# A change to a kernel

A Trainium2 kernel in Tile for eight cores. Each change is traced through the code before it is run; then its result is given, and at the end why.

## The inputs

From the reference program:

~~~python
D_MODEL = 1024
BATCH = 1
SEQ = 1024
DEPTH = 1
DEC_BATCH = 1
DEC_SEQ = 512
PAST_LEN = 128
PLE_DIM = 256
ATTN_WIDTH = D_MODEL // 2
LRU_WIDTH = D_MODEL - ATTN_WIDTH
N_HEADS = 8
HEAD_V = ATTN_WIDTH // N_HEADS
HEAD_QK = HEAD_V // 2
ATTN_SCALE = HEAD_QK ** -0.5
Q_BLOCK = 128
N_BUCKETS = 32
MAX_DIST = 128
LRU_BLOCKS = 8
LRU_BW = LRU_WIDTH // LRU_BLOCKS
LRU_C = 8.0
CONV_W = 4
CONV_LEFT = 2
IN_COLS = 4 * ATTN_WIDTH + 2 * LRU_WIDTH
EPS = 1e-6
kernel_name = "hybrid_diffattn_rglru_encoder"
_drawn_inputs = setup_float32
def setup_float32(seed: int = 0) -> dict:
    key = jax.random.key(0)
    ks = jax.random.split(key, 32)
    f32 = jnp.float32
    nrm = lambda k, s, sc: jax.random.normal(k, s, f32) * sc
    a0 = jax.random.uniform(ks[20], (DEPTH, 2, LRU_WIDTH), f32, 0.9, 0.999)
    s0 = a0 ** (1.0 / LRU_C)
    lru_lambda = jnp.log(s0) - jnp.log1p(-s0)
    return {
        "x_prompt": nrm(ks[0], (BATCH, SEQ, D_MODEL), 1.0),
        "x_sample": nrm(ks[1], (DEC_BATCH, DEC_SEQ, D_MODEL), 1.0),
        "p_prompt": nrm(ks[2], (DEPTH, BATCH, SEQ, PLE_DIM), 1.0),
        "p_sample": nrm(ks[3], (DEPTH, DEC_BATCH, DEC_SEQ, PLE_DIM), 1.0),
        "g_norm": 1.0 + nrm(ks[4], (DEPTH, D_MODEL), 0.02),
        "w_in": nrm(ks[5], (DEPTH, D_MODEL, IN_COLS), D_MODEL ** -0.5),
        "q_norm": 1.0 + nrm(ks[6], (DEPTH, HEAD_QK), 0.02),
        "k_norm": 1.0 + nrm(ks[7], (DEPTH, HEAD_QK), 0.02),
        "lam_q1": nrm(ks[8], (DEPTH, HEAD_QK), 0.1),
        "lam_k1": nrm(ks[9], (DEPTH, HEAD_QK), 0.1),
        "lam_q2": nrm(ks[10], (DEPTH, HEAD_QK), 0.1),
        "lam_k2": nrm(ks[11], (DEPTH, HEAD_QK), 0.1),
        "sub_norm": 1.0 + nrm(ks[12], (DEPTH, HEAD_V), 0.02),
        "rel_bias": nrm(ks[13], (N_BUCKETS, N_HEADS), 0.5),
        "conv_w": nrm(ks[14], (DEPTH, CONV_W, LRU_WIDTH), CONV_W ** -0.5),
        "conv_b": nrm(ks[15], (DEPTH, LRU_WIDTH), 0.01),
        "w_a": nrm(ks[16], (DEPTH, 2, LRU_BLOCKS, LRU_BW, LRU_BW), LRU_BW ** -0.5),
        "b_a": nrm(ks[17], (DEPTH, 2, LRU_WIDTH), 0.1),
        "w_x": nrm(ks[18], (DEPTH, 2, LRU_BLOCKS, LRU_BW, LRU_BW), LRU_BW ** -0.5),
        "b_x": nrm(ks[19], (DEPTH, 2, LRU_WIDTH), 0.1),
        "lru_lambda": lru_lambda,
        "w_out": nrm(ks[21], (DEPTH, ATTN_WIDTH + LRU_WIDTH, D_MODEL), (ATTN_WIDTH + LRU_WIDTH) ** -0.5),
        "w_ple": nrm(ks[22], (DEPTH, PLE_DIM, D_MODEL), PLE_DIM ** -0.5),
        "w_pg": nrm(ks[23], (DEPTH, D_MODEL, D_MODEL), D_MODEL ** -0.5),
        "g_ple": 1.0 + nrm(ks[24], (DEPTH, D_MODEL), 0.02),
    }
def setup_float32(seed=0):
    import zlib
    import numpy as np
    out = dict(_drawn_inputs(seed))
    spreads = {}
    factors = {'g_norm': 4.446,
     'q_norm': 8.0,
     'k_norm': 8.0,
     'lam_q1': 5.955,
     'lam_k1': 8.0,
     'lam_q2': 2.747,
     'lam_k2': 4.581,
     'sub_norm': 31.708,
     'b_a': 7.87,
     'b_x': 6.099,
     'g_ple': 34.016,
     'conv_b': 5.393}
    for name, (base, spread) in spreads.items():
        noise = np.random.default_rng([zlib.crc32(name.encode()), seed]).standard_normal(out[name].shape)
        drawn = base * np.exp(spread * noise) if base else spread * noise
        out[name] = __import__('jax').numpy.asarray(drawn.astype(out[name].dtype))
    for name, factor in factors.items():
        out[name] = (out[name] * factor).astype(out[name].dtype)
    return out
def setup_inputs():
    return {k: jnp.asarray(v).astype(jnp.bfloat16) for k, v in setup_float32(0).items()}
~~~

## The kernel

This version passes the check below.

~~~python
import numpy as np
import concourse.tile as tile
import concourse.bass as bass
from concourse import mybir
from concourse.libnrt import get_dma_mask_from_physical, logical_to_physical_core_id
from concourse.replica_groups import CoreAddress
F32 = mybir.dt.float32
BF = mybir.dt.bfloat16
F16 = mybir.dt.float16
F32R = mybir.dt.float32r
AF = mybir.ActivationFunctionType
ALU = mybir.AluOpType
AX = mybir.AxisListType
A8 = ("core_a", "core_b", "hbm")
EPS = 1e-6
LAM_INIT = 0.2
_HALF = [(0, 0, 0), (1, 1, 1), (2, 2, 2), (3, 3, 3), (4, 4, 4), (5, 5, 5), (6, 6, 6), (7, 7, 7),
         (8, 8, 11), (9, 12, 15), (10, 16, 22), (11, 23, 31), (12, 32, 45), (13, 46, 63), (14, 64, 90),
         (15, 91, 1024)]
ORDER = (
    "wqk gA2 gB2 hA2 hB2 gi2 gA0 rp2 sq2 R2 hA0 w24@P bk2 ri2 gB0 gi0 hB0 sq0 rp0 R0 nq2 kc2@D gA1 bk0 ri0 pa pd@P "
    "pb lg200 tt200 ex20 gB1 gi1 nq0 pc kc0@P hA1 hB1 sq1 rp1 R1 lg210 lg220 tt210 tt220 bk1 rt20 pA1 ri1 ex21 nq1 "
    "dg20@P pA2 pB1 xv1 ex22 rt21 dg21@A pB2 xv2 vt1 v11@A lg230 tt230 wt20 wc20@A vt2 v12@A lg100 cv2 yy2 pp pq@A "
    "kc1@P lg101 tt100 tt101 wt21 wc21@A lg110 ep1 eq1@A ep2 lg111 lg120 tt110 tt111 ex23 pA0 ex10 eq2@D rt22 "
    "dg22@A lg121 pB0 es2 xv0 gt2 w46@P ga2 rt10 dg10@P ep0 eq0@D ex11 tt120 qA2 qB2 cv1 yy1 gg2 th2 sg2 tt121 "
    "lg130 tt130 rt23 dg23@D cv0 yy0 gt1 ga1 gx1 vt0 lg131 tt131 wt22 wt23 ex12 pv20 pv21 gt0 ga0 gx0 rt11 dg11@D "
    "wc22@D v10@D pv22 wc23@D lg000 tt000 pv23 eo2 e22 e32 lg001 tt001 wt10 wt11 wc10@D wc11@D qA1 qB1 lg010 lg011 "
    "ex13 e42 at2 rt13 es1 gg1 dg13@D lg020 la qA0 qB0 tt010 mx2 rt12 dg12@P ex00 tt011 ex01 gg0 lb1 gx2 lm1@P pv10 "
    "pv11 wt12 wc12@A wt13 wc13@A th1 lb0 tt020 lm0@P rt00 dg00@P lg021 lg030 sc1 lo2 tt021 ex02 th0 pv12 pv13 eo1 "
    "rt01 dg01@P lx2 | sd2 sg1 lg031 wt00 wc00@A tt030 tt031 ex03 wt01 wc01@A rt02 dg02@D wt02 e21 fi2 fh2 fb2@A "
    "sc0 e31 e41 at1 rt03 dg03@D mx1 lo1 lx1 sd1 wt03 ft2 fc2@D pv00 pv01 fg2 wc02@D pv02 es0 wc03@A pv03 lo0 eo0 "
    "e20 sg0 lx0 fs2 fe2 fi1 fh1 e30 e40 at0 mx0 sd0 fq2 fu2@D fp2 fv2 fb1@A ft1 fc1@D fg1 fr2 fo2 st2 fs1 fe1 fq1 "
    "fi0 fh0 fb0@A ft0 fc0@D fp1 fv1 fr1 fu1@P fo1 st1 fg0 fs0 fe0 fq0 fp0 fu0@P fv0 fr0 fo0 st0 "
)
def input_shard_spec():
    return {
        "rel_bias": (None, A8),
        "conv_w": (None, None, A8),
        "conv_b": (None, A8),
        "w_a": (None, None, A8, None, None),
        "w_x": (None, None, A8, None, None),
        "b_a": (None, None, A8),
        "b_x": (None, None, A8),
        "lru_lambda": (None, None, A8),
    }
def _onehot():
    oh = np.zeros((32, 512), np.float16)
    for b, lo, hi in _HALF:
        for n in range(lo, min(hi, 256) + 1):
            if n <= 255:
                oh[b, 255 - n] = 1
            if n > 0:
                oh[16 + b, 255 + n] = 1
    return oh
def _consts():
    eye = np.eye(128, dtype=np.float16)
    sel = np.zeros((128, 256), np.float16)
    sel[15, 0:128] = 1
    sel[31, 128:256] = 1
    fw = np.zeros((128, 128), np.float16)
    bw = np.zeros((128, 128), np.float16)
    for p in range(64):
        fw[p, 64 + p] = bw[64 + p, 64 + p] = 1
    c16 = np.concatenate([eye, sel, fw, bw], 1)
    c32 = np.zeros((128, 260), np.float32)
    for p in range(128):
        c32[p, p % 64] = c32[p, 64 + p % 64] = 1
        c32[p, 128 + 32 * (p // 32):128 + 32 * (p // 32) + 32] = 1
    c32[:, 256] = [-32 ** -0.5 if (p // 32) % 2 == 0 else 1.0 for p in range(128)]
    c32[:, 257] = -0.5
    c32[:, 258] = EPS
    c32[:, 259] = EPS * EPS
    return c16, c32
def _rev(hi, n):
    lo = hi - n
    return slice(hi, lo if lo >= 0 else None, -1)
def kernel(tc, ins, outs):
    nc = tc.nc
    c16n, c32n = _consts()
    d16 = nc.inline_tensor(c16n, name="c16const")
    d32 = nc.inline_tensor(c32n, name="c32const")
    doh = nc.inline_tensor(_onehot(), name="ohconst")
    pid_s = nc.sync.partition_id()
    ET = mybir.EngineType
    with (
        tc.manual_schedule(engines={ET.Activation, ET.PE, ET.DVE, ET.Pool}),
        tc.sbuf_pool(name="cst", bufs=1) as cst,
        tc.sbuf_pool(name="wk", bufs=2) as wk,
        tc.psum_pool(name="big", bufs=3) as big,
        tc.psum_pool(name="sml", bufs=2) as sml,
        tc.tile_pool(name="dr", bufs=1, space=bass.MemoryType.DRAM) as dr,
    ):
        def tmp(name, dt=F32):
            return wk.tile([128, 512], dt, name=name, tag="f", bufs=5)
        def bank(name, shape=(128, 512), dt=F32):
            return sml.tile(list(shape), dt, name=name, tag="s")
        SEQ = {0: (0, 0), 1: (0, 512), 2: (1, 0)}
        xsrc = [ins["x_prompt"][0, 0:512, :], ins["x_prompt"][0, 512:1024, :], ins["x_sample"][0]]
        xT = [wk.tile([128, 8, 512], BF, name="xT", tag="m8", bufs=3) for _ in range(3)]
        wl = wk.tile([128, 8, 6, 64], BF, name="wl", tag="tr", bufs=1)
        wsrc = ins["w_in"][0].rearrange("(k p) (g c) -> p k g c", p=128, c=512)
        slot = {0: 0, 1: 1, 4: 2, 2: 3, 3: 4, 5: 5}
        def load_x(c):
            nc.sync.dma_start_transpose(out=xT[c][:], in_=xsrc[c])
        def load_w(g):
            nc.sync.dma_start(out=wl[:, :, slot[g], :], in_=wsrc[:, :, g, bass.ds(pid_s * 64, 64)])
        tbl = cst.tile([32, 1], BF, name="tbl")
        oh = wk.tile([32, 512], F16, name="oh", tag="ti", bufs=1)
        c32 = cst.tile([128, 260], F32, name="c32")
        c16 = cst.tile([128, 640], F16, name="c16")
        gn = cst.tile([128, 8], BF, name="gn")
        sp = cst.tile([128, 16], BF, name="sp")
        cw = cst.tile([64, 4], BF, name="cw")
        Kt = [cst.tile([96, 1024], F16, name="KtP"), cst.tile([96, 512], F16, name="KtS")]
        Qt = [cst.tile([128, 1024], F16, name="QtP"), cst.tile([128, 512], F16, name="QtS")]
        wa = cst.tile([128, 128], BF, name="wa")
        wx = cst.tile([128, 128], BF, name="wx")
        lv = cst.tile([128, 4, 32], BF, name="lv")
        XV = [cst.tile([128, 1027], BF, name="XVP"), cst.tile([128, 515], BF, name="XVS")]
        V1 = [cst.tile([128, 8, 64], BF, name="V1P"), cst.tile([128, 4, 64], BF, name="V1S")]
        ident = c16[:, 0:128]
        nhalf = c32[:, 257:258]
        epsc = c32[:, 258:259]
        eps2 = c32[:, 259:260]
        nc.vector.memset(sp[:], 0.0)
        nc.vector.memset(wa[:], 0.0)
        nc.vector.memset(wx[:], 0.0)
        for s, n in ((0, 1024), (1, 512)):
            nc.vector.memset(XV[s][:, 0:2], 0.0)
            nc.vector.memset(XV[s][:, n + 2:n + 3], 0.0)
        def col(dst, src):
            nc.gpsimd.dma_start(out=dst, in_=src)
        nc.scalar.dma_start(out=oh[:], in_=doh[:])
        nc.sync.dma_start(out=tbl[:], in_=ins["rel_bias"][:, :])
        load_x(2)
        nc.scalar.dma_start(out=c32[:], in_=d32[:])
        nc.scalar.preload_act_table_set("natural_log_exp_and_others")
        nc.gpsimd.dma_start(out=c16[:], in_=d16[:])
        nc.gpsimd.dma_start(out=gn[:], in_=ins["g_norm"][0].rearrange("(k p) -> p k", p=128))
        load_w(0)
        load_w(1)
        load_x(0)
        load_x(1)
        for g in (4, 2, 3, 5):
            load_w(g)
        for i in range(2):
            col(sp[64 * i:64 * i + 32, 0:1], ins["q_norm"].rearrange("o n -> n o"))
            col(sp[64 * i + 32:64 * i + 64, 0:1], ins["k_norm"].rearrange("o n -> n o"))
        fp = big.tile([1, 512], F32, name="fp", tag="b")
        nc.tensor.matmul(fp[:], lhsT=tbl[:], rhs=oh[:], start=True, stop=True)
        frow = cst.tile([1, 512], BF, name="frow")
        nc.scalar.mul(frow[:], fp[:], -1.0)
        fd = dr.tile([128, 512], BF, name="fd")
        nc.scalar.dma_start(out=fd[:], in_=frow[0:1, :].unsqueeze(1).to_broadcast([1, 128, 512]))
        for d in range(2):
            col(wa[64 * d:64 * d + 64, 64 * d:64 * d + 64], ins["w_a"][0, d, 0])
            col(wx[64 * d:64 * d + 64, 64 * d:64 * d + 64], ins["w_x"][0, d, 0])
        BS = cst.tile([128, 1920], BF, name="BS")
        skew = bass.AP(tensor=fd[:].tensor, offset=fd[:].offset + 127, ap=[[511, 128], [1, 384]])
        nc.gpsimd.dma_start(out=BS[:, 768:1152], in_=skew)
        for i in range(2):
            col(sp[64 * i:64 * i + 64, 4:5], ins["conv_b"].rearrange("o n -> n o"))
        col(cw[:], ins["conv_w"][0].rearrange("t n -> n t"))
        col(sp[:, 1:2], ins["b_a"][0].rearrange("d (n o) -> (d n) o", o=1))
        col(sp[:, 2:3], ins["b_x"][0].rearrange("d (n o) -> (d n) o", o=1))
        col(sp[:, 3:4], ins["lru_lambda"][0].rearrange("d (n o) -> (d n) o", o=1))
        col(sp[0:64, 5:6], ins["sub_norm"].rearrange("o n -> n o"))
        for i, n in enumerate(("lam_q1", "lam_q2", "lam_k1", "lam_k2")):
            col(lv[:, i, :], ins[n][0].partition_broadcast(128))
        wple = cst.tile([128, 2, 1024], BF, name="wple")
        nc.sync.dma_start(out=wple[:], in_=ins["w_ple"][0].rearrange("(k p) n -> p k n", p=128))
        gpl = cst.tile([128, 512], BF, name="gpl")
        for half in range(2):
            nc.sync.dma_start(out=gpl[64 * half:64 * half + 64, :],
                              in_=ins["g_ple"][0, 512 * half:512 * half + 512].partition_broadcast(64))
        pt = cst.tile([128, 256], BF, name="pt")
        pts = cst.tile([64, 256], BF, name="pts")
        xo = []
        for r in range(3):
            src = ins["x_prompt"][0] if r < 2 else ins["x_sample"][0]
            psrc = ins["p_prompt"][0, 0] if r < 2 else ins["p_sample"][0, 0]
            row = pid_s * 64 + (512 * r if r < 2 else 0)
            t = cst.tile([128, 512], BF, name=f"xo{r}")
            for half in range(2):
                nc.sync.dma_start(out=t[64 * half:64 * half + 64, :],
                                  in_=src[bass.ds(row, 64), 512 * half:512 * half + 512])
            xo.append(t)
            nc.sync.dma_start(out=pt[64 * r:64 * r + 64, :] if r < 2 else pts[:], in_=psrc[bass.ds(row, 64), :])
        wo = cst.tile([128, 8, 1024], BF, name="wo")
        nc.sync.dma_start(out=wo[0:64], in_=ins["w_out"][0, 0:512, :].rearrange("(r p) n -> p r n", p=64))
        nc.sync.dma_start(out=wo[64:128], in_=ins["w_out"][0, 512:1024, :].rearrange("(r p) n -> p r n", p=64))
        wpg = cst.tile([128, 8, 1024], BF, name="wpg")
        nc.sync.dma_start(out=wpg[:], in_=ins["w_pg"][0].rearrange("(k p) n -> p k n", p=128))
        gnf = cst.tile([128, 8], F32, name="gnf")
        nc.vector.tensor_copy(gnf[:], gn[:])
        wg = cst.tile([128, 8, 384], F16, name="wg")
        ops = {}
        def scale(e, out, in_, s):
            if e == "A":
                nc.scalar.mul(out, in_, s)
            else:
                (nc.vector if e == "D" else nc.gpsimd).tensor_scalar(out, in_, s, None, op0=ALU.mult)
        def cpy(e, out, in_):
            if e == "A":
                nc.scalar.copy(out, in_)
            else:
                (nc.vector if e == "D" else nc.gpsimd).tensor_copy(out, in_)
        def op(*key):
            return lambda fn: ops.setdefault("".join(str(k) for k in key), fn)
        @op("wqk")
        def _():
            for k in range(8):
                nc.vector.tensor_scalar(wg[:, k, 0:128].rearrange("p (c g d) -> p g c d", c=2, g=2),
                                        wl[:, k, 0:2, :].rearrange("p g (c d) -> p g c d", c=2),
                                        gnf[:, k:k + 1], None, op0=ALU.mult)
        def scale_w(e, a, b):
            for k in range(8):
                scale(e, wg[:, k, 64 * a:64 * b], wl[:, k, a:b, :].rearrange("p g c -> p (g c)"), gnf[:, k:k + 1])
        op("w24")(lambda e="D": scale_w(e, 2, 4))
        op("w46")(lambda e="D": scale_w(e, 4, 6))
        ones = cst.tile([128, 256], F32R, name="ones")
        nc.vector.tensor_scalar(ones[:, 0:128], c32[:, 0:128], 0.0, 1.0, op0=ALU.mult, op1=ALU.add)
        nc.vector.tensor_scalar(ones[:, 128:256], c32[:, 0:128], 0.0, EPS / 32, op0=ALU.mult, op1=ALU.add)
        blk = cst.tile([128, 128], F32R, name="blk")
        nc.vector.tensor_copy(blk[:], c32[:, 128:256])
        identb = cst.tile([128, 128], BF, name="identb")
        nc.vector.tensor_copy(identb[:], ident)
        pairsum = cst.tile([128, 128], F32, name="pairsum")
        nc.gpsimd.tensor_copy(pairsum[:], c32[:, 0:128])
        t2 = big.tile([128, 2], F32, name="t2", tag="b")
        for i in range(2):
            nc.tensor.matmul(t2[:, i:i + 1], lhsT=c16[0:32, 128 + 128 * i:256 + 128 * i], rhs=tbl[:], start=True, stop=True)
        tb2 = cst.tile([128, 2], F32, name="tb2")
        nc.vector.tensor_scalar(tb2[:], t2[:], -1.0, None, op0=ALU.mult)
        gain = cst.tile([128, 1], F32, name="gain")
        nc.vector.tensor_tensor(out=gain[:], in0=sp[:, 0:1], in1=c32[:, 256:257], op=ALU.mult)
        nc.scalar.copy(BS[:, 0:768], tb2[:, 0:1].to_broadcast([128, 768]))
        nc.scalar.copy(BS[:, 1152:1920], tb2[:, 1:2].to_broadcast([128, 768]))
        S = {}
        def seq_tile(k, s):
            if (k, s) not in S:
                S[k, s] = wk.tile([128, (1024, 512)[s]], F32, name=f"{k}{s}", bufs=1)
            return S[k, s]
        def qk_ops(c):
            s, off = SEQ[c]
            def gram(ts):
                if ("gr", c) not in S:
                    S["gr", c] = bank("gr", (128, 4, 128))
                for t in ts:
                    for k in range(8):
                        xs = xT[c][:, k, 128 * t:128 * t + 128]
                        nc.tensor.matmul(S["gr", c][:, t, :], lhsT=xs, rhs=xs, start=(k == 0), stop=(k == 7))
            op("gA", c)(lambda: gram((0, 1)))
            op("gB", c)(lambda: gram((2, 3)))
            @op("gi", c)
            def _():
                gi = S["gi", c] = tmp("gi", F32R)
                nc.vector.tensor_tensor(out=gi[:].rearrange("p (t x) -> p t x", t=4), in0=S["gr", c][:],
                                        in1=ident.unsqueeze(1).to_broadcast([128, 4, 128]), op=ALU.mult)
            def qk(ks):
                if ("b1", c) not in S:
                    S["b1", c] = big.tile([128, 2, 512], F32, name="b1", tag="b")
                for k in ks:
                    nc.tensor.matmul(S["b1", c][:, 0, :], lhsT=wg[:, k, 0:128], rhs=xT[c][:, k, :], start=(k == 0), stop=(k == 7))
            op("hA", c)(lambda: qk(range(4)))
            op("hB", c)(lambda: qk(range(4, 8)))
            @op("rp", c)
            def _():
                rp = S["rp", c] = bank("rp")
                nc.tensor.matmul(rp[:], lhsT=ones[:, 0:128], rhs=S["gi", c][:], start=True, stop=True)
                nc.tensor.matmul(S["b1", c][:, 1, :], lhsT=ones[:, 128:256], rhs=S["gi", c][:], start=True, stop=False)
            @op("sq", c)
            def _():
                sq = S["sq", c] = tmp("sq", F32R)
                nc.scalar.activation(sq[:], S["b1", c][:, 0, :], AF.Square)
            @op("bk", c)
            def _():
                nc.tensor.matmul(S["b1", c][:, 1, :], lhsT=blk[:], rhs=S["sq", c][:], start=False, stop=True)
            @op("R", c)
            def _():
                rt = S["R", c] = seq_tile("rms", s)[:, off:off + 512]
                nc.scalar.activation(rt, S["rp", c][:], AF.Ln, scale=1.0 / 1024, bias=epsc)
                nc.scalar.activation(rt, rt, AF.Exp, scale=-0.5)
            @op("ri", c)
            def _():
                ri = S["ri", c] = tmp("ri")
                nc.scalar.activation(ri[:], S["b1", c][:, 1, :], AF.Ln, scale=1.0 / 32, bias=eps2)
                nc.scalar.activation(ri[:], ri[:], AF.Exp, scale=-0.5)
            @op("nq", c)
            def _():
                nc.vector.scalar_tensor_tensor(out=Qt[s][:, off:off + 512], in0=S["b1", c][:, 0, :], scalar=gain[:],
                                               in1=S["ri", c][:], op0=ALU.mult, op1=ALU.mult)
            @op("kc", c)
            def _(e="D"):
                for h in (0, 64):
                    cpy(e, Kt[s][h:h + 32, off:off + 512], Qt[s][h + 32:h + 64, off:off + 512])
        SG = cst.tile([128, 1536], BF, name="SG")
        def vg_ops(c):
            s, off = SEQ[c]
            def project(name, a, ks):
                if (name, c) not in S:
                    S[name, c] = bank(name)
                for k in ks:
                    nc.tensor.matmul(S[name, c][:], lhsT=wg[:, k, a:a + 128], rhs=xT[c][:, k, :], start=(k == 0), stop=(k == 7))
            op("pA", c)(lambda: project("b2", 128, range(4)))
            op("pB", c)(lambda: project("b2", 128, range(4, 8)))
            op("qA", c)(lambda: project("b3", 256, range(4)))
            op("qB", c)(lambda: project("b3", 256, range(4, 8)))
            @op("xv", c)
            def _():
                nc.vector.tensor_tensor(out=XV[s][:, 2 + off:514 + off], in0=S["b2", c][:], in1=S["R", c], op=ALU.mult)
            @op("vt", c)
            def _():
                vp = S["vp", c] = bank("vp", (128, 4, 64), BF)
                for t in range(4):
                    nc.tensor.transpose(vp[:, t, :], XV[s][64:128, 2 + off + 128 * t:130 + off + 128 * t], identb[64:128, 64:128])
            @op("v1", c)
            def _(e="D"):
                cpy(e, V1[s][:, off // 128:off // 128 + 4, 0:64], S["vp", c][:])
            @op("gg", c)
            def _():
                gg = S["gg", c] = wk.tile([128, 512], BF, name="gg", bufs=2)
                nc.vector.tensor_tensor(out=gg[:], in0=S["b3", c][:], in1=S["R", c], op=ALU.mult)
            @op("th", c)
            def _():
                th = S["th", c] = tmp("th")
                nc.scalar.activation(th[:], S["gg", c][:], AF.Tanh, scale=0.5)
            @op("sg", c)
            def _():
                th = S["th", c]
                nc.gpsimd.tensor_scalar(th[:], th[:], 1.0, None, op0=ALU.add)
                nc.gpsimd.tensor_tensor(out=SG[:, 512 * c:512 * c + 512], in0=th[:], in1=S["gg", c][:], op=ALU.mult)
        spf = cst.tile([128, 16], F32, name="spf")
        hb = cst.tile([128, 2], F32, name="hb")
        s1 = cst.tile([128, 4], F32, name="s1")
        spc = cst.tile([128, 2], F32, name="spc")
        gsa = cst.tile([64, 1], F32, name="gsa")
        lp = cst.tile([128, 2, 32], F32, name="lp")
        le = cst.tile([128, 2], F32, name="le")
        nlam = cst.tile([128, 1], F32, name="nlam")
        cwf = cst.tile([64, 4], F32, name="cwf")
        dcw = cst.tile([64, 4, 64], BF, name="dcw")
        @op("pa")
        def _():
            nc.vector.tensor_copy(spf[:], sp[:])
            nc.vector.tensor_copy(cwf[:], cw[:])
            nc.vector.tensor_scalar(s1[:, 0:1], spf[:, 3:4], -1.0, None, op0=ALU.mult)
            nc.vector.tensor_tensor(out=s1[:, 1:2], in0=s1[:, 0:1], in1=spf[:, 3:4], op=ALU.min)
            nc.vector.tensor_tensor(out=lp[:], in0=lv[:, 0:2, :], in1=lv[:, 2:4, :], op=ALU.mult)
            nc.vector.tensor_reduce(out=le[:], in_=lp[:], op=ALU.add, axis=AX.X)
            nc.vector.tensor_scalar(hb[:], spf[:, 1:3], 0.5, None, op0=ALU.mult)
            nc.vector.tensor_scalar(gsa[:], spf[0:64, 5:6], 0.5 * (1.0 - LAM_INIT), None, op0=ALU.mult)
            nc.vector.tensor_scalar(s1[:, 0:1], s1[:, 0:1], 0.0, None, op0=ALU.max)
        @op("pd")
        def _(e="D"):
            for j in range(4):
                scale(e, dcw[:, j, :], identb[0:64, 0:64], cwf[:, j:j + 1])
        @op("pb")
        def _():
            nc.scalar.activation(s1[:, 2:3], s1[:, 1:2], AF.Exp)
            nc.scalar.activation(s1[:, 2:3], s1[:, 2:3], AF.Ln, bias=1.0)
            nc.scalar.activation(le[:], le[:], AF.Exp)
        @op("pc")
        def _():
            nc.vector.tensor_tensor(out=s1[:, 3:4], in0=s1[:, 0:1], in1=s1[:, 2:3], op=ALU.add)
            nc.vector.tensor_scalar(spc[:, 0:1], s1[:, 3:4], 2.0, None, op0=ALU.mult)
            nc.vector.tensor_scalar(spc[:, 1:2], s1[:, 3:4], -4.0, None, op0=ALU.mult)
            nc.vector.tensor_tensor(out=nlam[:], in0=le[:, 1:2], in1=le[:, 0:1], op=ALU.subtract)
            nc.vector.tensor_scalar(nlam[:], nlam[:], -LAM_INIT, None, op0=ALU.add)
        def lru_tile(k):
            if k not in S:
                tag = {"y": "y3", "tr": "tr", "ti": "ti"}[k]
                S[k] = wk.tile([128, 1536], BF if k == "y" else F32, name=k, tag=tag, bufs=1)
            return S[k]
        def gate_ops(r):
            s, t0 = SEQ[r]
            n = 1024 if s == 0 else 512
            w = slice(512 * r, 512 * r + 512)
            @op("cv", r)
            def _():
                yp = S["yp", r] = bank("yp")
                for j in range(4):
                    nc.tensor.matmul(yp[0:64, :], lhsT=dcw[:, j, :], rhs=XV[s][0:64, t0 + j:t0 + j + 512],
                                     start=(j == 0), stop=(j == 3))
                    nc.tensor.matmul(yp[64:128, :], lhsT=dcw[:, j, :], rhs=XV[s][0:64, _rev(n - 1 - t0 + j, 512)],
                                     start=(j == 0), stop=(j == 3))
            @op("yy", r)
            def _():
                nc.scalar.activation(lru_tile("y")[:, w], S["yp", r][:], AF.Identity, bias=spf[:, 4:5])
            @op("gt", r)
            def _():
                y = lru_tile("y")
                gp = S["gp", r] = big.tile([128, 2, 512], F32, name="gp", tag="b")
                nc.tensor.matmul(gp[:, 0, :], lhsT=wa[:], rhs=y[:, w], start=True, stop=True)
                nc.tensor.matmul(gp[:, 1, :], lhsT=wx[:], rhs=y[:, w], start=True, stop=True)
            @op("ga", r)
            def _():
                gp = S["gp", r]
                nc.scalar.activation(lru_tile("tr")[:, w], gp[:, 0, :], AF.Tanh, scale=0.5, bias=hb[:, 0:1])
                nc.scalar.activation(lru_tile("ti")[:, w], gp[:, 1, :], AF.Tanh, scale=0.5, bias=hb[:, 1:2])
            @op("gx", r)
            def _():
                ti, y = lru_tile("ti"), lru_tile("y")
                nc.gpsimd.tensor_scalar(ti[:, w], ti[:, w], 1.0, None, op0=ALU.add)
                nc.gpsimd.tensor_tensor(out=ti[:, w], in0=ti[:, w], in1=y[:, w], op=ALU.mult)
            @op("lo", r)
            def _():
                y = S["y"]
                o = 0 if s == 0 else 1024
                hs = S["hs", r] = bank("hs")
                nc.tensor.matmul(hs[:], lhsT=c16[:, 384:512], rhs=y[:, o + t0:o + t0 + 512], start=True, stop=False)
                nc.tensor.matmul(hs[:], lhsT=c16[:, 512:640], rhs=y[:, _rev(o + n - 1 - t0, 512)], start=False, stop=True)
            @op("lx", r)
            def _():
                nc.vector.scalar_tensor_tensor(out=mix[r][64:128, :], in0=S["hs", r][64:128, :], scalar=0.5,
                                               in1=SG[64:128, 512 * r:512 * r + 512], op0=ALU.mult, op1=ALU.mult)
        @op("la")
        def _():
            tr = lru_tile("tr")
            for s, w in ((1, slice(1024, 1536)), (0, slice(0, 1024))):
                nc.scalar.activation(seq_tile("a", s)[:], tr[:, w], AF.Exp, scale=spc[:, 1:2], bias=spc[:, 1:2])
            nc.scalar.activation(tr[:], tr[:], AF.Tanh, scale=spc[:, 0:1], bias=spc[:, 0:1])
            nc.scalar.activation(tr[:], tr[:], AF.Sqrt, scale=0.25)
            nc.scalar.preload_act_table_set("exp_and_others")
        def scan_ops(s):
            w = slice(0, 1024) if s == 0 else slice(1024, 1536)
            @op("lb", s)
            def _(e="D"):
                tr, a = S["tr"], S["a", s]
                if e == "D":
                    nc.vector.scalar_tensor_tensor(out=tr[:, w], in0=a[:], scalar=1.0, in1=tr[:, w], op0=ALU.add, op1=ALU.mult)
                else:
                    a1 = wk.tile([128, 512], F32, name="a1", tag="f", bufs=5)
                    for h in range(0, a.shape[1], 512):
                        v = slice(w.start + h, w.start + h + 512)
                        nc.gpsimd.tensor_scalar(a1[:], a[:, h:h + 512], 1.0, None, op0=ALU.add)
                        nc.gpsimd.tensor_tensor(out=tr[:, v], in0=a1[:], in1=tr[:, v], op=ALU.mult)
            @op("lm", s)
            def _(e="P"):
                (nc.vector if e == "D" else nc.gpsimd).tensor_tensor(out=S["ti"][:, w], in0=S["ti"][:, w], in1=S["tr"][:, w], op=ALU.mult)
            @op("sc", s)
            def _():
                nc.vector.tensor_tensor_scan(out=S["y"][:, w], data0=S["a", s][:], data1=S["ti"][:, w], initial=0.0,
                                             op0=ALU.mult, op1=ALU.add)
        mix = [cst.tile([128, 512], BF, name=f"mix{r}") for r in range(3)]
        pT = cst.tile([128, 2, 192], BF, name="pT")
        epre = [cst.tile([128, 512], BF, name=f"epre{r}") for r in range(3)]
        def ple_ops():
            @op("pp")
            def _():
                pp = S["pp"] = bank("pp", (128, 2, 192), BF)
                for k in range(2):
                    nc.tensor.transpose(pp[:, k, 0:128], pt[:, k * 128:(k + 1) * 128], identb[:])
                    nc.tensor.transpose(pp[:, k, 128:192], pts[:, k * 128:(k + 1) * 128], identb[0:64, 0:64])
            op("pq")(lambda e="A": cpy(e, pT[:], S["pp"][:]))
            def one(r):
                @op("ep", r)
                def _():
                    ep = S["ep", r] = bank("ep")
                    for k in range(2):
                        for half in range(2):
                            nc.tensor.matmul(ep[64 * half:64 * half + 64, :], lhsT=pT[:, k, 64 * r:64 * r + 64],
                                             rhs=wple[:, k, 512 * half:512 * half + 512], start=(k == 0), stop=(k == 1))
                op("eq", r)(lambda e="A": cpy(e, epre[r][:], S["ep", r][:]))
            for r in range(3):
                one(r)
        def att_ops(r):
            s, q0 = SEQ[r]
            nh = 2 if s == 0 else 1
            n = 512 * nh
            nk = n // 128
            sm = cst.tile([128, 2, 4], F32, name=f"sm{r}")
            mn = cst.tile([128, 2, 4, 2], F32, name=f"mn{r}")
            def one(qt):
                qa = q0 + 128 * qt
                def half(kh):
                    u0 = 896 - qa + 512 * kh
                    @op("lg", r, qt, kh)
                    def _():
                        t = S["lg", r, qt, kh] = big.tile([128, 2, 512], F32, name="lg", tag="b")
                        for c in range(2):
                            nc.tensor.matmul(t[:, c, :], lhsT=Qt[s][64 * c:64 * c + 32, qa:qa + 128],
                                             rhs=Kt[s][64 * c:64 * c + 32, 512 * kh:512 * kh + 512], start=True, stop=True)
                    @op("tt", r, qt, kh)
                    def _():
                        if kh == 0:
                            if nh == 2:
                                S["L", r, qt] = [wk.tile([128, n], F32, name="L", bufs=5)[:] for _ in range(2)]
                            else:
                                t = wk.tile([128, 2, n], F32, name="L", bufs=5)
                                S["L", r, qt] = [t[:, c, :] for c in range(2)]
                        for c in range(2):
                            nc.vector.tensor_tensor_reduce(
                                out=S["L", r, qt][c][:, 512 * kh:512 * kh + 512], in0=S["lg", r, qt, kh][:, c, :],
                                in1=BS[:, u0:u0 + 512], op0=ALU.add, op1=ALU.min, scale=1.0,
                                scalar=3.0e38 if kh == 0 else mn[:, c, qt, 0:1], accum_out=mn[:, c, qt, kh:kh + 1])
                for kh in range(nh):
                    half(kh)
                @op("ex", r, qt)
                def _():
                    P = S["P", r, qt] = wk.tile([128, 2, 1024], BF, name="P", bufs=4)
                    for c in range(2):
                        nc.scalar.activation(P[:, c, 0:n], S["L", r, qt][c], AF.Exp, scale=-1.0,
                                             bias=mn[:, c, qt, nh - 1:nh], accum_out=sm[:, c, qt:qt + 1])
                @op("rt", r, qt)
                def _():
                    ra = wk.tile([128, 1], F32, name="ra", bufs=4)
                    nc.vector.reciprocal(ra[:], sm[:, 1, qt:qt + 1])
                    nc.vector.scalar_tensor_tensor(out=ra[:], in0=ra[:], scalar=nlam[:], in1=sm[:, 0, qt:qt + 1],
                                                   op0=ALU.mult, op1=ALU.mult)
                    S["ra", r, qt] = ra
                @op("dg", r, qt)
                def _(e="D"):
                    dg = S["dg", r, qt] = wk.tile([128, 128], BF, name="dg", bufs=3)
                    scale(e, dg[:], identb[:], S["ra", r, qt][:])
                @op("wt", r, qt)
                def _():
                    t = S["wt", r, qt] = big.tile([128, 8, 128], F32, name="wt", tag="b")
                    P = S["P", r, qt]
                    for kt in range(nk):
                        nc.tensor.matmul(t[:, kt, :], lhsT=P[:, 0, 128 * kt:128 * kt + 128], rhs=identb[:],
                                         start=True, stop=False)
                        nc.tensor.matmul(t[:, kt, :], lhsT=P[:, 1, 128 * kt:128 * kt + 128], rhs=S["dg", r, qt][:],
                                         start=False, stop=True)
                @op("wc", r, qt)
                def _(e="A"):
                    W = S["W", r, qt] = wk.tile([128, 8, 128], BF, name="W", bufs=2)
                    cpy(e, W[:, 0:nk, :], S["wt", r, qt][:, 0:nk, :])
                @op("pv", r, qt)
                def _():
                    if ("pv", r) not in S:
                        S["pv", r] = bank("pv", (128, 4, 64))
                    for kt in range(nk):
                        nc.tensor.matmul(S["pv", r][:, qt, :], lhsT=S["W", r, qt][:, kt, :], rhs=V1[s][:, kt, :],
                                         start=(kt == 0), stop=(kt == nk - 1))
            for qt in range(4):
                one(qt)
            @op("es", r)
            def _():
                se = S["se", r] = wk.tile([128, 4], F32, name="se")
                nc.vector.scalar_tensor_tensor(out=se[:], in0=sm[:, 0, :], scalar=EPS, in1=sm[:, 0, :], op0=ALU.mult, op1=ALU.mult)
            @op("eo", r)
            def _():
                o2 = S["o2", r] = wk.tile([128, 4, 64], F32, name="o2", bufs=1)
                nc.scalar.activation(o2[:], S["pv", r][:], AF.Square)
            @op("e2", r)
            def _():
                sv = S["sv", r] = wk.tile([128, 4], F32, name="sv")
                nc.vector.tensor_reduce(out=sv[:], in_=S["o2", r][:], op=ALU.add, axis=AX.X)
                nc.vector.scalar_tensor_tensor(out=sv[:], in0=sv[:], scalar=1.0 / 64, in1=S["se", r][:], op0=ALU.mult, op1=ALU.add)
            @op("e3", r)
            def _():
                rv = S["rv", r] = wk.tile([128, 4], F32, name="rv")
                nc.gpsimd.tensor_tensor(out=rv[:], in0=S["sv", r][:], in1=nhalf.to_broadcast([128, 4]), op=ALU.pow)
            @op("e4", r)
            def _():
                on = S["on", r] = wk.tile([128, 4, 64], BF, name="on")
                nc.vector.tensor_tensor(out=on[:], in0=S["pv", r][:], in1=S["rv", r][:].unsqueeze(2).to_broadcast([128, 4, 64]), op=ALU.mult)
            @op("at", r)
            def _():
                at = S["at", r] = bank("at", (64, 512), BF)
                for q in range(4):
                    nc.tensor.transpose(at[:, 128 * q:128 * q + 128], S["on", r][:, q, :], identb[:])
            @op("mx", r)
            def _():
                nc.vector.scalar_tensor_tensor(out=mix[r][0:64, :], in0=S["at", r][:], scalar=gsa[:],
                                               in1=SG[0:64, 512 * r:512 * r + 512], op0=ALU.mult, op1=ALU.mult)
        mT = [cst.tile([128, 8, 64], BF, name=f"mT{r}") for r in range(3)]
        rcv = [(cst if r == 0 else dr).tile([128, 8, 512], BF, name=f"rcv{r}") for r in range(3)]
        def fin_ops(r):
            @op("sd", r)
            def _():
                inc = cc.remote_dma_broadcast_einops(mT[r][:], mix[r][:], remote_sem=cc.sems[2 * r], rearrange="R p (S a) -> S p R a")
                cc.wait_inc(cc.sems[2 * r], inc, acquire=[mT[r][:]])
            @op("fi", r)
            def _():
                hg = S["hg", r] = big.tile([128, 2, 512], F32, name="hg", tag="b")
                nc.tensor.matmul(hg[:, 0, :], lhsT=identb[:], rhs=xo[r][:], start=True, stop=False)
            @op("fh", r)
            def _():
                hg = S["hg", r]
                for rr in range(8):
                    for half in range(2):
                        nc.tensor.matmul(hg[64 * half:64 * half + 64, 0, :], lhsT=mT[r][:, rr, :],
                                         rhs=wo[:, rr, 512 * half:512 * half + 512], start=False, stop=(rr == 7))
            @op("fb", r)
            def _(e="A"):
                hb_ = S["hb", r] = wk.tile([128, 512], BF, name="hb_")
                cpy(e, hb_[:], S["hg", r][:, 0, :])
            @op("ft", r)
            def _():
                tp = S["ht", r] = bank("htp", (128, 4, 128), BF)
                for j in range(4):
                    nc.tensor.transpose(tp[:, j, :], S["hb", r][:, 128 * j:128 * j + 128], identb[:])
            @op("fc", r)
            def _(e="D"):
                hT = S["hT", r] = wk.tile([128, 4, 128], BF, name="hT")
                cpy(e, hT[:], S["ht", r][:])
            @op("fg", r)
            def _():
                for k in range(8):
                    lh = S["hT", r][:, k % 4, 64 * (k // 4):64 * (k // 4) + 64]
                    for half in range(2):
                        nc.tensor.matmul(S["hg", r][64 * half:64 * half + 64, 1, :], lhsT=lh,
                                         rhs=wpg[:, k, 512 * half:512 * half + 512], start=(k == 0), stop=(k == 7))
            @op("fs", r)
            def _():
                tg = S["tg", r] = tmp("tg")
                nc.scalar.activation(tg[:], S["hg", r][:, 1, :], AF.Tanh, scale=0.5)
            @op("fe", r)
            def _():
                e2 = S["e2", r] = tmp("e2")
                nc.vector.scalar_tensor_tensor(out=e2[:], in0=S["tg", r][:], scalar=1.0, in1=epre[r][:], op0=ALU.add, op1=ALU.mult)
            @op("fq", r)
            def _():
                es = S["es", r] = wk.tile([128, 1], F32, name="es")
                nc.scalar.activation(S["tg", r][:], S["e2", r][:], AF.Square, accum_out=es[:])
            @op("fu", r)
            def _(e="D"):
                eg = S["eg", r] = tmp("eg")
                (nc.vector if e == "D" else nc.gpsimd).tensor_tensor(out=eg[:], in0=S["e2", r][:], in1=gpl[:], op=ALU.mult)
            @op("fp", r)
            def _():
                sp2 = S["sp2", r] = bank("sp2", (128, 1))
                nc.tensor.matmul(sp2[:], lhsT=pairsum[:], rhs=S["es", r][:], start=True, stop=True)
            @op("fv", r)
            def _():
                ev = S["ev", r] = wk.tile([128, 1], F32, name="ev")
                nc.vector.tensor_scalar(ev[:], S["sp2", r][:], 1.0 / 1024, 4 * EPS, op0=ALU.mult, op1=ALU.add)
            @op("fr", r)
            def _():
                er = S["er", r] = wk.tile([128, 1], F32, name="er")
                nc.gpsimd.tensor_tensor(out=er[:], in0=S["ev", r][:], in1=nhalf, op=ALU.pow)
            @op("fo", r)
            def _():
                ob = S["ob", r] = wk.tile([128, 512], BF, name="ob", bufs=3)
                nc.vector.scalar_tensor_tensor(out=ob[:], in0=S["eg", r][:], scalar=S["er", r][:], in1=S["hg", r][:, 0, :],
                                               op0=ALU.mult, op1=ALU.add)
            @op("st", r)
            def _():
                dst = outs[0][0, 512 * r:512 * r + 512, :] if r < 2 else outs[1][0]
                dv = dst.rearrange("(R t) (h f) -> h t R f", R=8, h=2)
                for arm in tc.SwitchCoreId([ET.Pool, ET.SP]):
                    me = arm.logical % 8
                    chip = [logical_to_physical_core_id(arm.logical - me + x, arm.node_id_4, trn_type="TRN2") for x in range(8)]
                    masks = [get_dma_mask_from_physical(x, chip[0]) for x in chip]
                    to = CoreAddress.from_physical(chip[0])
                    cc.remote_dma(rcv[r][:, me, :], S["ob", r][:], remote_sem=cc.sems[2 * r + 1], pid=to.pnc,
                                  routing_id=to.rid, dma_engine_mask=masks[me])
                    if me == 0:
                        cc.wait_inc(cc.sems[2 * r + 1], sum(bin(x).count("1") for x in masks), acquire=[rcv[r][:]])
                        for half in range(2):
                            nc.sync.dma_start(out=dv[half], in_=rcv[r][64 * half:64 * half + 64, :, :])
        for c in range(3):
            qk_ops(c)
            vg_ops(c)
            gate_ops(c)
            att_ops(c)
            fin_ops(c)
        scan_ops(0)
        scan_ops(1)
        ple_ops()
        def run(name):
            name, _, e = name.partition("@")
            ops[name](*([e] if e else []))
        first, second = ORDER.split("|")
        for name in first.split():
            run(name)
        nc.gpsimd.tensor_copy(mT[0][0:64, 0, 0:1], Qt[0][0:64, 1023:1024])
        with tc.collective(replica_groups=[list(range(8))],
                           shared_outs=[t[:] for t in mT] + [t[:] for t in rcv], sems=6) as cc:
            for name in second.split():
                run(name)
~~~

## The check

Each version is built for the chip and then run in the instruction-level simulator with its race detector on. The run must end, and the outputs must be finite and agree with the reference within bounds. A version can fail by a data race, a semaphore race, a deadlock, NaN or inf, wrong values, a read of memory that it has not written, or a refusal by the build. The simulator fills memory that was never written with NaN and refuses most reads of bytes that still belong to an earlier tile. Tile gives a tile its slot at its first write; tiles of one tag take their slots in the order in which the code first writes them, while other ready work may be reordered; a deadlock over slots is found when the kernel is built.

## Change 1, to the kernel above

~~~diff
--- before.py
+++ after.py
@@ -18,19 +18,19 @@
          (8, 8, 11), (9, 12, 15), (10, 16, 22), (11, 23, 31), (12, 32, 45), (13, 46, 63), (14, 64, 90),
          (15, 91, 1024)]
 ORDER = (
-    "wqk gA2 gB2 hA2 hB2 gi2 gA0 rp2 sq2 R2 hA0 w24@P bk2 ri2 gB0 gi0 hB0 sq0 rp0 R0 nq2 kc2@D gA1 bk0 ri0 pa pd@P "
-    "pb lg200 tt200 ex20 gB1 gi1 nq0 pc kc0@P hA1 hB1 sq1 rp1 R1 lg210 lg220 tt210 tt220 bk1 rt20 pA1 ri1 ex21 nq1 "
-    "dg20@P pA2 pB1 xv1 ex22 rt21 dg21@A pB2 xv2 vt1 v11@A lg230 tt230 wt20 wc20@A vt2 v12@A lg100 cv2 yy2 pp pq@A "
-    "kc1@P lg101 tt100 tt101 wt21 wc21@A lg110 ep1 eq1@A ep2 lg111 lg120 tt110 tt111 ex23 pA0 ex10 eq2@D rt22 "
-    "dg22@A lg121 pB0 es2 xv0 gt2 w46@P ga2 rt10 dg10@P ep0 eq0@D ex11 tt120 qA2 qB2 cv1 yy1 gg2 th2 sg2 tt121 "
-    "lg130 tt130 rt23 dg23@D cv0 yy0 gt1 ga1 gx1 vt0 lg131 tt131 wt22 wt23 ex12 pv20 pv21 gt0 ga0 gx0 rt11 dg11@D "
-    "wc22@D v10@D pv22 wc23@D lg000 tt000 pv23 eo2 e22 e32 lg001 tt001 wt10 wt11 wc10@D wc11@D qA1 qB1 lg010 lg011 "
-    "ex13 e42 at2 rt13 es1 gg1 dg13@D lg020 la qA0 qB0 tt010 mx2 rt12 dg12@P ex00 tt011 ex01 gg0 lb1 gx2 lm1@P pv10 "
-    "pv11 wt12 wc12@A wt13 wc13@A th1 lb0 tt020 lm0@P rt00 dg00@P lg021 lg030 sc1 lo2 tt021 ex02 th0 pv12 pv13 eo1 "
-    "rt01 dg01@P lx2 | sd2 sg1 lg031 wt00 wc00@A tt030 tt031 ex03 wt01 wc01@A rt02 dg02@D wt02 e21 fi2 fh2 fb2@A "
-    "sc0 e31 e41 at1 rt03 dg03@D mx1 lo1 lx1 sd1 wt03 ft2 fc2@D pv00 pv01 fg2 wc02@D pv02 es0 wc03@A pv03 lo0 eo0 "
-    "e20 sg0 lx0 fs2 fe2 fi1 fh1 e30 e40 at0 mx0 sd0 fq2 fu2@D fp2 fv2 fb1@A ft1 fc1@D fg1 fr2 fo2 st2 fs1 fe1 fq1 "
-    "fi0 fh0 fb0@A ft0 fc0@D fp1 fv1 fr1 fu1@P fo1 st1 fg0 fs0 fe0 fq0 fp0 fu0@P fv0 fr0 fo0 st0 "
+    "wqk gA2 gB2 hA2 hB2 gi2 rp2 sq2 bk2 gA0 ri2 nq2 kc2@P hA0 gB0 gi0 R2 hB0 rp0 sq0 pa lg200 tt200 bk0 ri0 nq0 R0 "
+    "gA1 gB1 lg210 w24@P tt210 lg220 gi1 pb tt220 pc ex20 rt20 dg20 ex21 hA1 hB1 rp1 sq1 lg230 tt230 R1 pA1 pB1 xv1 "
+    "bk1 ri1 wt20 wc20@D nq1 kc1@D pA0 w46@P kc0@P pB0 xv0 vt1 v11@D lg100 rt21 tt100 lg101 lg110 ex22 ex23 rt22 "
+    "dg21 rt23 dg23 tt101 tt110 dg22 pp pq@A pd@P cv1 yy1 cv0 yy0 ep1 eq1@A wt21 wc21@A vt0 v10@D lg111 tt111 ex10 "
+    "ex11 qA2 qB2 gg2 th2 lg000 tt000 es2 lg001 tt001 gt1 ga1 gx1 pA2 pB2 rt11 xv2 dg11 rt10 lg120 gt0 ga0 gx0 ep2 "
+    "eq2@A cv2 yy2 lg121 tt120 tt121 wt22 ex00 vt2 v12@D ep0 eq0@D gt2 ga2 pv20 pv21 wc22@D wt23 wc23@D lg130 pv22 "
+    "dg10 ex12 pv23 eo2 lg131 tt130 tt131 wt10 wt11 wc10@D e22 e32 sg2 wc11@D rt12 dg12 qA1 qB1 rt00 gg1 lg010 "
+    "lg011 lg020 e42 qA0 qB0 ex13 tt010 tt011 gg0 tt020 rt13 lg021 tt021 es1 dg13 at2 wt12 pv10 pv11 lg030 la lb1 "
+    "gx2 lm1@P mx2 dg00 lb0 lm0@P sc1 wc12@A ex01 wt13 tt030 wt00 pv12 wc13@A pv13 th1 lo2 lx2 rt01 | sd2 eo1 e21 "
+    "e31 ex02 dg01 wc00@A lg031 tt031 ex03 rt02 e41 th0 wt01 wc01@A sg1 dg02 wt02 sc0 rt03 dg03 at1 mx1 lo1 wt03 "
+    "lx1 es0 pv00 pv01 sd1 sg0 wc02@D fi2 fh2 pv02 wc03@A pv03 eo0 e20 e30 e40 lo0 lx0 fb2@A fi1 fh1 ft2 fc2@D at0 "
+    "mx0 sd0 fb1@A ft1 fc1@D fg2 fs2 fe2 fu2@P fq2 fg1 fs1 fe1 fq1 fy0 fp2 fv2 fr2 fu1@D fo2 st2 fx0 fc0@A fi0 fgA0 "
+    "fsA0 fp1 fv1 feA0 fr1 fo1 st1 fgB0 fsB0 feB0 fu0@D fqA0 fh0 fqB0 fp0 fv0 fr0 fo0 st0 "
 )
 def input_shard_spec():
     return {
@@ -338,6 +338,7 @@
         lp = cst.tile([128, 2, 32], F32, name="lp")
         le = cst.tile([128, 2], F32, name="le")
         nlam = cst.tile([128, 1], F32, name="nlam")
+        identn = cst.tile([128, 128], F32, name="identn")
         cwf = cst.tile([64, 4], F32, name="cwf")
         dcw = cst.tile([64, 4, 64], BF, name="dcw")
         @op("pa")
@@ -367,6 +368,7 @@
             nc.vector.tensor_scalar(spc[:, 1:2], s1[:, 3:4], -4.0, None, op0=ALU.mult)
             nc.vector.tensor_tensor(out=nlam[:], in0=le[:, 1:2], in1=le[:, 0:1], op=ALU.subtract)
             nc.vector.tensor_scalar(nlam[:], nlam[:], -LAM_INIT, None, op0=ALU.add)
+            nc.vector.tensor_scalar(identn[:], ident, nlam[:], None, op0=ALU.mult)
         def lru_tile(k):
             if k not in S:
                 tag = {"y": "y3", "tr": "tr", "ti": "ti"}[k]
@@ -506,13 +508,11 @@
                 def _():
                     ra = wk.tile([128, 1], F32, name="ra", bufs=4)
                     nc.vector.reciprocal(ra[:], sm[:, 1, qt:qt + 1])
-                    nc.vector.scalar_tensor_tensor(out=ra[:], in0=ra[:], scalar=nlam[:], in1=sm[:, 0, qt:qt + 1],
-                                                   op0=ALU.mult, op1=ALU.mult)
                     S["ra", r, qt] = ra
                 @op("dg", r, qt)
-                def _(e="D"):
+                def _():
                     dg = S["dg", r, qt] = wk.tile([128, 128], BF, name="dg", bufs=3)
-                    scale(e, dg[:], identb[:], S["ra", r, qt][:])
+                    nc.vector.tensor_scalar(dg[:], identn[:], S["ra", r, qt][:], sm[:, 0, qt:qt + 1], op0=ALU.mult, op1=ALU.mult)
                 @op("wt", r, qt)
                 def _():
                     t = S["wt", r, qt] = big.tile([128, 8, 128], F32, name="wt", tag="b")
@@ -592,29 +592,53 @@
                 tp = S["ht", r] = bank("htp", (128, 4, 128), BF)
                 for j in range(4):
                     nc.tensor.transpose(tp[:, j, :], S["hb", r][:, 128 * j:128 * j + 128], identb[:])
+            @op("fy", r)
+            def _():
+                t = S["fx", r] = bank("fx", (128, 8, 64))
+                for k in range(8):
+                    h = 64 * (k // 4)
+                    nc.tensor.matmul(t[:, k, :], lhsT=xo[r][:, 128 * (k % 4):128 * (k % 4) + 128],
+                                     rhs=identb[:, h:h + 64], start=(k == 0), stop=False)
+            @op("fx", r)
+            def _():
+                for k in range(8):
+                    for rr in range(8):
+                        nc.tensor.matmul(S["fx", r][:, k, :], lhsT=wo[:, rr, 128 * k:128 * k + 128], rhs=mT[r][:, rr, :],
+                                         start=False, stop=(k == 7 and rr == 7))
             @op("fc", r)
             def _(e="D"):
                 hT = S["hT", r] = wk.tile([128, 4, 128], BF, name="hT")
-                cpy(e, hT[:], S["ht", r][:])
-            @op("fg", r)
-            def _():
-                for k in range(8):
-                    lh = S["hT", r][:, k % 4, 64 * (k // 4):64 * (k // 4) + 64]
-                    for half in range(2):
-                        nc.tensor.matmul(S["hg", r][64 * half:64 * half + 64, 1, :], lhsT=lh,
-                                         rhs=wpg[:, k, 512 * half:512 * half + 512], start=(k == 0), stop=(k == 7))
-            @op("fs", r)
-            def _():
-                tg = S["tg", r] = tmp("tg")
-                nc.scalar.activation(tg[:], S["hg", r][:, 1, :], AF.Tanh, scale=0.5)
-            @op("fe", r)
-            def _():
-                e2 = S["e2", r] = tmp("e2")
-                nc.vector.scalar_tensor_tensor(out=e2[:], in0=S["tg", r][:], scalar=1.0, in1=epre[r][:], op0=ALU.add, op1=ALU.mult)
-            @op("fq", r)
-            def _():
-                es = S["es", r] = wk.tile([128, 1], F32, name="es")
-                nc.scalar.activation(S["tg", r][:], S["e2", r][:], AF.Square, accum_out=es[:])
+                if r == 0:
+                    cpy(e, hT[:].rearrange("p j (h t) -> p h j t", h=2), S["fx", r][:].rearrange("p (h j) t -> p h j t", h=2))
+                else:
+                    cpy(e, hT[:], S["ht", r][:])
+            cols = [slice(0, 512)] if r else [slice(0, 256), slice(256, 512)]
+            es = wk.tile([128, 2], F32, name="es", bufs=3)
+            def gate(i, w):
+                t = "AB"[i] if r == 0 else ""
+                @op("fg" + t, r)
+                def _():
+                    for k in range(8):
+                        lh = S["hT", r][:, k % 4, 64 * (k // 4):64 * (k // 4) + 64]
+                        for half in range(2):
+                            nc.tensor.matmul(S["hg", r][64 * half:64 * half + 64, 1, w], lhsT=lh,
+                                             rhs=wpg[:, k, 512 * half + w.start:512 * half + w.stop], start=(k == 0), stop=(k == 7))
+                @op("fs" + t, r)
+                def _():
+                    if i == 0:
+                        S["tg", r] = tmp("tg")
+                    nc.scalar.activation(S["tg", r][:, w], S["hg", r][:, 1, w], AF.Tanh, scale=0.5)
+                @op("fe" + t, r)
+                def _():
+                    if i == 0:
+                        S["e2", r] = tmp("e2")
+                    nc.vector.scalar_tensor_tensor(out=S["e2", r][:, w], in0=S["tg", r][:, w], scalar=1.0, in1=epre[r][:, w],
+                                                   op0=ALU.add, op1=ALU.mult)
+                @op("fq" + t, r)
+                def _():
+                    nc.scalar.activation(S["tg", r][:, w], S["e2", r][:, w], AF.Square, accum_out=es[:, i:i + 1])
+            for i, w in enumerate(cols):
+                gate(i, w)
             @op("fu", r)
             def _(e="D"):
                 eg = S["eg", r] = tmp("eg")
@@ -622,7 +646,8 @@
             @op("fp", r)
             def _():
                 sp2 = S["sp2", r] = bank("sp2", (128, 1))
-                nc.tensor.matmul(sp2[:], lhsT=pairsum[:], rhs=S["es", r][:], start=True, stop=True)
+                for i in range(len(cols)):
+                    nc.tensor.matmul(sp2[:], lhsT=pairsum[:], rhs=es[:, i:i + 1], start=(i == 0), stop=(i == len(cols) - 1))
             @op("fv", r)
             def _():
                 ev = S["ev", r] = wk.tile([128, 1], F32, name="ev")
~~~

### Trace

1. The hunks in order.
 - `ORDER` is rewritten, which moves first writes for the tags `s`, `b`, `f`, `P`, `L`, `W`, `dg` and `ra`. `fb0` and `ft0` vanish. `fy0`, `fx0` and the A/B names appear.
 - `identn` [128,128] F32 is added in `cst` and filled in `pc`.
 - `rt` keeps only the reciprocal. `dg` becomes one DVE `tensor_scalar` with two pointer scalars.
 - `fy` and `fx` write a new `fx` bank, (128,8,64) F32, tag `s`.
 - `fc0` copies from it. `fg/fs/fe/fq` are split by columns for r=0.
 - `es` becomes [128,2] with three buffers, and `fp` sums its columns.

2. Does every name resolve? `dg` takes no argument now, and all twelve `dg` entries come without `@`. For r=0, `t = "AB"[i]` registers `fgA0` to `fqB0`; for r=1,2 the plain names are used, matching `fg2 fs2 fe2 fq2` and their r=1 forms. `sd` and `st`, the only users of `cc`, all stand after `|`. The names resolve.

3. Values of `dg`. Before: `ra = (1/sm1)*nlam*sm0`, times the identity. Now `identn = ident*nlam`, then `dg = identn*ra*sm0`. These are the same product, rounded to BF once. Both pointer scalars are F32; the Trainium skill page on VectorE requires two [P,1] scalars to share a dtype. `identn` is written in `pc`, and the order is `pb tt220 pc ex20 rt20 dg20`, so the write is earlier. `sm[:,0,qt]` comes from `ex`, always before its `rt`. Correct.

4. The `fx` bank holds 8×64×4 = 2048 bytes, one bank. `fy` k=0 has `start=True` with M=128, so all four quadrants of the bank lose their bits. Would k=1..7 with `start=False` add stale data? The skill's PSUM page states that such a matmul overwrites where the bit is clear, and columns 64k are disjoint for each k, so k=1 and k=7 overwrite. `fx0` then adds 8 products per k with no further start. Between `fy0` and `fx0`, `fp2` starts a group in a bank of tag `s`, but it takes the other slot, since `fx` is live until `fc0`. The stop flag appears only on the last matmul; the same page says that last_mm has no effect. Sound.

5. Indices of `fx`. k=0: lhsT `xo[0][:,0:128]`, rhs `identb[:,0:64]` gives x[token t, feature m]. k=5: h=64, columns 128:256, hence feature 512+128+m = 640+m. `wo[:, rr, 640:768]` matches. K=128 covers both halves of `wo` and of `mT`. `fc0` maps block 4h+j to `hT[:, j, 64h+t]`, and `fg` reads `[k%4, 64*(k//4)]`: k=5 reads j=1, h=1. They agree. ACT may read PSUM and write BF to SBUF.

6. Split gate. `fgA0` writes bank 1 of `hg`, columns 0:256; `fgB0` starts again in that bank. Does it destroy A? Only bits are cleared and A's sums are complete, so the data stays. `fsA0` reads the bank that `fgB0` writes; Tile serializes same-bank pairs of two engines. `fi0` writes bank 0 first and `fh0` accumulates there before `fo0`; the starts of `fgA0/fgB0` are in bank 1 and leave bank 0's bits. `fu0` follows `feB0`. `fqA0` overwrites tg 0:256 after `feA0` read it. `fp0` follows `fqB0` and sums both columns; for r=1,2 only column 0 is read, and it was written.

7. Tag `s`, two slots. First trips: gr2 (freed gi2), rp2 (freed R2), gr0 (gi0), rp0 after `R2`. Middle: pv2 holds one slot from `pv20` to `e42`; meanwhile only b3 of c=1 needs the other, freed by `gg1`. at2 with pv1: `mx2` precedes `lo2`. pv0 from `pv00` to `e40` has nothing but itself until `lo0`. Last: htp2, at0, htp1 are each freed before `fy0`; then fx plus sp2, sp1. No two are held while a third is needed.

8. Tag `b`, three slots of two banks. b1 of c=0 with lg20; later b1 of c=1, lg23 and wt20, `nq1` following. `lg010 lg011 lg020` fill all three after `wc11`, and `lg021` follows `tt020`. wt12, lg030, wt13: `wc12` comes before wt13, and `tt030` before `wt00`. wt02, wt03 and hg2 are three, with `wc01` earlier. `fi0` follows `fo2`. No cycle arises.

9. The other tags. `L`, five slots: 22, 23 and two for 10 is four; 00 and 12 make four; 01 and 02 four; `ex01` precedes `tt030`. `P`, four: 23, 10, 11, 00, then 12 after `wt23`; 13 after `wt10 wt11`. `W`, two: `pv20 pv21` precede `wc22`; `pv22` and `pv23` precede `wc10` and `wc11`; `pv11` precedes `wc13`; `pv00 pv01` precede `wc02`, `wc03`. `dg`, three: dg22 after `wt20`, dg11 after `wt21`, dg10 after `wt23`, dg03 after `wt00`. `ra`: four suffice. `gg`: `sg2` precedes `gg0`. `f`: eg2, tg1, e2 and eg1 are at most four, then `fo2` and `fo1` free. `hT`: `fg2` precedes `fc0`. `es`: three tiles, three slots.

10. Producers before consumers in the moved order. `xv1` and `xv0` precede `cv1`, which reads both halves, the first reversed; `pd` precedes it. `xv2` precedes `cv2`. `w24` precedes `pA1`, `w46` precedes `qA2`, and both free `wl` before `ga1` writes `tr`, which shares its slot. `kc0` and `kc1` precede `lg100`. `v10`, `v11` precede `pv10`. All three `ga` precede `la`; `sc0` precedes `lo1`; `sg1` precedes `mx1`, `sg0` precedes `lx0`. Each remote send precedes its own wait on every core, and no core's send of round r depends on a later round. Nothing is read early.

11. Space: `cst` about 92.2 KB and `wk` about 115.6 KB, near 207.8 KB against about 212,800 bytes. `identn` adds 512 bytes and `es` under 100. It fits with about 5 KB left before small padding.

12. Weighing: no fault was met. The riskiest new access is `fx` accumulating in a bank started only at k=0; `start=(k == 0)` over the whole bank, with disjoint columns, closes it. The residual risk is a slip in the long reordering. The forecast is a pass.

Verdict before the run: it passes the check (chance of passing: 86 in 100).

### Result

The version passed the check.

## Why change 1 passed

A near version failed with a data race:

~~~text
concourse.bass_interp.WorkerRaceCondition: Worker process crashed during simulation: 1 (exit code 1), 2 (exit code 1), 3 (exit code 1), 4 (exit code 1), 5 (exit code 1), 6 (exit code 1), 7 (exit code 1), 8 (exit code 1)
[cut]
~~~

From that version to this one:

~~~diff
--- before.py
+++ after.py
@@ -598,6 +598,6 @@
                 for k in range(8):
                     h = 64 * (k // 4)
-                    nc.tensor.matmul(t[:, k, :], lhsT=xo[r][h:h + 64, 128 * (k % 4):128 * (k % 4) + 128],
-                                     rhs=identb[h:h + 64, h:h + 64], start=(k == 0), stop=False)
+                    nc.tensor.matmul(t[:, k, :], lhsT=xo[r][:, 128 * (k % 4):128 * (k % 4) + 128],
+                                     rhs=identb[:, h:h + 64], start=(k == 0), stop=False)
             @op("fx", r)
             def _():
~~~

The fragile place is `fy`. Its tile `bank("fx", (128, 8, 64))` is F32, 8×64×4 = 2048 bytes, so all eight matmuls write one PSUM bank.

In the near version `lhsT=xo[r][h:h + 64, ...]` has h = 0 for k = 0..3 and h = 64 for k = 4..7. The operands are 64 partitions deep and start at partition 0 or 64, so they occupy two different row tiles of the array.

The rule that decides is a skill page's: the Trainium skill on PSUM says different row tiles may not access the same bank at the same time and leaves the ordering to software. Queue order between two TensorE writes does not supply it. Likely the reported pair includes k = 3 and k = 4; the message says only `WorkerRaceCondition` and names none.

This version reads `xo[r][:, ...]` with `rhs=identb[:, h:h + 64]`. Every matmul is 128 rows deep, so there is one row tile. The identity's columns h to h+63 still pick the same 64 rows, so the values agree. `fx` also has K = 128.

The passing `lg` matmuls also start at partitions 0 and 64, but `t[:, c, :]` gives each c its own 2048-byte bank.

On a chip. No chip run of this version is shown, and a pass in the simulator leaves that open.

The trace in hindsight. The forecast was right. Step 5 comes nearest to the deciding line: it reads the full-depth operands and shows that "k=0: lhsT `xo[0][:,0:128]`" gives the right features. Neither it nor step 4 asks which array rows the eight matmuls occupy, so the row-tile hazard is not closed; step 12 names the accumulation bits as the main risk.

Step 8 overcounts at "wt02, wt03 and hg2 are three": `wc02@D` precedes `fi2`, so wt02 has been read before hg2 is first written, and no more than two of the three overlap in code order.

Step 10 overstates at "its own wait on every core": in `st` only the arm with `me == 0` calls `cc.wait_inc`, and the call holds no engine; it makes that core's later accesses of the acquired buffer wait for the count.

The pass shows that the tiles of step 11 fit and that the slots of steps 7 to 9 do not deadlock in this build; it does not confirm the byte counts.

To carry over. When several matmuls share one PSUM bank, check the start partition and depth of their operands: slices starting at partitions 0 and 64 with 64 rows are different row tiles, and queue order alone does not keep them apart.
